# A change to a kernel

A Trainium2 kernel in raw Bass. Each change is traced through the code before it is run; then its result is given, and at the end why.

## The inputs

From the reference program:

~~~python
D_MODEL = 1024
BATCH = 1
SEQ = 256
DEPTH = 1
N_HEADS_ATTN = 8
HEAD_DIM = 64
D_ATTN = N_HEADS_ATTN * HEAD_DIM
Q_BLOCK = 128
D_SSM = D_MODEL // 2
SSM_GROUP = 16
N_SSM_GROUPS = D_SSM // SSM_GROUP
SSM_STATE = 64
DT_MIN = 1e-3
DT_MAX = 1e-1
N_EXPERT_GROUPS = 4
EXPERTS_PER_GROUP = 8
N_EXPERTS = N_EXPERT_GROUPS * EXPERTS_PER_GROUP
TOP_K = 2
D_EXPERT = D_MODEL // 4
D_IN_PROJ = 3 * D_ATTN + N_HEADS_ATTN + D_SSM + 2 * D_MODEL
EPS = 1e-6
NEG_INF = -1e30
DEPTH_2 = 2
N_MIXERS = 2
MEM_LEN = 256
MEM_HEADS = 4
MEM_WIDTH = MEM_HEADS * HEAD_DIM
MIX_WIDTH = D_MODEL - MEM_WIDTH
CONV_WIDTH = 31
MOBA_HEADS = MIX_WIDTH // HEAD_DIM
MOBA_BLOCK = 256
MOBA_TOPK = 3
Q_CHUNK = 64
N_GROUPS = 4
EXPERT_TOPK = 2
D_EXPERT_2 = 512
LN_EPS = 1e-5
DEEPNORM_ALPHA = (2 * DEPTH_2) ** 0.25
DEEPNORM_BETA = (8 * DEPTH_2) ** -0.25
N_CONV_LAYERS = (DEPTH_2 + 1) // 2
N_MOBA_LAYERS = DEPTH_2 // 2
_drawn_inputs = setup_inputs
def setup_inputs(seed=0):
    out = dict(first_inputs(seed))
    for name, value in second_inputs(seed + 1).items():
        if name != "x":
            out[name + "_2"] = value
    return out
def setup_inputs(seed=0):
    import zlib
    import numpy as np
    out = dict(_drawn_inputs(seed))
    spreads = {}
    factors = {'norm_mix_g': 3.116,
     'q_norm_g': 8.0,
     'k_norm_g': 5.363,
     'ssm_A_re': 64.0,
     'ssm_B_re': 3.074,
     'ssm_C_re': 2.871,
     'b_router_group': 12.714,
     'b_router_expert': 14.719,
     'conv_dw_b_2': 5.36,
     'conv_ln_g_2': 74.06,
     'conv_ln_b_2': 71.112,
     'b_rg_2': 7.703,
     'b_re_2': 21.683,
     'norm_ffn_g': 3.304}
    for name, (base, spread) in spreads.items():
        noise = np.random.default_rng([zlib.crc32(name.encode()), seed]).standard_normal(out[name].shape)
        drawn = base * np.exp(spread * noise) if base else spread * noise
        out[name] = __import__('jax').numpy.asarray(drawn.astype(out[name].dtype))
    for name, factor in factors.items():
        out[name] = (out[name] * factor).astype(out[name].dtype)
    return out
~~~

## The kernel

This version passes the check below. Parts that the changes do not touch are left out, as marked.

~~~python
from contextlib import ExitStack
import numpy as np
import concourse.bass as bass
from concourse import mybir
ALU = mybir.AluOpType
ACT = mybir.ActivationFunctionType
AX = mybir.AxisListType
F32 = mybir.dt.float32
I32 = mybir.dt.int32
P = 128
D = 1024
KD = D // P
T = 256
TH = T // P
HD = 64
NE, NG, EPG = 32, 4, 8
# ... lines 17 to 24 left out
NIDS = T + CAPS["e2"]
BLOCK = 32
NJ = 16
NQ = 4
HALF_T = 128
LEVELS = 7
SIGMOID_AT = 4
POOL_LEVELS = 4
KEYS_AT, VALUES_AT = 2, 3
TAPS = 31
# ... lines 35 to 41 stand in the diff
SLOT = 4096
NSLOT = 6
NBUF = 4
NBUF1 = 2
# ... lines 46 to 51 left out
VEC = {}
_n = 0
for _name, _w in (("mix_g", KD), ("qg", 1), ("kg", 1), ("a_re", NJ), ("a_im", NJ), ("log_dt", NJ),
                  ("d_skip", NQ), ("dw_b", MT), ("ln_g", MT), ("ln_b", MT), ("dw_w", MT * TAPS),
# ... lines 56 to 69 left out
def _build(ctx, nc, ins, out):
    def sb(name, shape, dt=F32):
        return ctx.enter_context(nc.sbuf_tensor(name, shape, dt))
    sems = {}
    def flag(name):
        if name not in sems:
            sems[name] = ctx.enter_context(nc.semaphore(name))
        return sems[name]
    space = sb("space", [P, NSLOT * SLOT + 15360])
# ... lines 79 to 81 left out
    x_sb = sb("x_sb", [P, TH, D])
    xT = sb("xT", [P, KD, T])
# ... lines 84 to 87 left out
    ones_row = sb("ones", [P, 2 * P])
    ones = ones_row[:, 0:P]
    before = sb("before", [P, P])
# ... lines 91 to 93 left out
    vec = sb("vec", [P, NVEC])
# ... lines 95 to 101 left out
    small = sb("small", [P, 256])
# ... lines 103 to 107 left out
    def at(off, *dims):
        n = int(np.prod(dims))
        a = arena[:, off:off + n]
        if len(dims) == 1:
            return a
        names = "abcd"[:len(dims)]
        return a.rearrange(f"p ({' '.join(names)}) -> p {' '.join(names)}",
                           **{c: d for c, d in zip(names[:-1], dims[:-1])})
    V = lambda name: vec[:, VEC[name][0]:VEC[name][1]]
    gates = at(0, 16, T)
    h_tok = at(0, TH, D)
# ... lines 119 to 121 left out
    mixedT = at(4096, KD, T)
# ... lines 123 to 128 left out
    yg = at(13312, NQ, T)
    ya = at(14336, 4, T)
    powers = ring[:, 3, :].rearrange("p (c j t) -> p c j t", c=2, j=NJ)
    b_rows = ring[:, 4, 0:1024].rearrange("p (c q s) -> p c q s", c=2, q=NQ)
# ... lines 133 to 152 stand in the diff
    qT3m = at(6144, 2, T)
    xh = at(0, TH, D)
    S = at(2048, 2, TH, P)
    S_half = at(12544, 256).bitcast(mybir.dt.bfloat16).rearrange("p (a h c) -> p a h c", a=2, h=TH)
    hi_mid = xT[:, :, :].rearrange("p k t -> p (k t)").bitcast(mybir.dt.bfloat16).rearrange("p (n h d) -> p n h d", n=2, h=TH)
# ... lines 158 to 161 left out
    xg = at(3328, 2, KD, P)
    sg = at(5376, 512)
    hT = at(5888, 4, P)
    og = at(6400, D)
# ... lines 166 to 208 left out
    rest = (og, tiles["e2"][3][:, 1, :, :].rearrange("p k c -> p (k c)"))
# ... lines 210 to 223 left out
    psum = ctx.enter_context(nc.psum_tensor("psum", [P, 8, 512], F32))
    bank_full = [flag(f"bank_full{b}") for b in range(8)]
    bank_free = [flag(f"bank_free{b}") for b in range(8)]
    plan, uses = {}, [0] * 8
    def use(name, bank):
        plan[name] = (bank, uses[bank])
        uses[bank] += 1
    turn = [0]
    def use2(*name):
        use(name, turn[0] % 2)
        turn[0] += 1
# ... lines 235 to 252 left out
        for th in range(TH):
            use2(w, th)
    use2("f")
    for th in range(TH):
        use2("v", th)
    for w in ("qT", "kT"):
        for th in range(TH):
# ... lines 260 to 271 left out
    for n in range(4):
        use2("res1", n)
    before_rank = {}
    def plan_moe(name):
        for n in range(4):
            use((name + "xT", n), (4, 5, 2, 3)[n] if name == "e3" else 2 + n)
        use((name + "logits",), 6)
        use((name + "count",), 6)
        before_rank[name] = uses[7]
        use((name + "rank",), 7)
    plan_moe("e1")
    before_moe = {"e1": list(uses)}
    use(("memk",), 5)
    use(("memv",), 6)
# ... lines 286 to 297 stand in the diff
    before_moe["e2"] = list(uses)
    plan_turn("x3T", 4)
    use2("qm3")
    for th in range(TH):
        use2("mv1", th)
    for n in range(3):
        use2("mq", n)
    plan_attention("at3m", 4)
    for n in range(3):
        use2("mk", n)
    for th in range(TH):
        use2("mv0", th)
    plan_attention("at3", 12)
    for n in range(4):
        use(("res3", n), (0, 1, 2, 3)[n])
    plan_moe("e3")
    before_moe["e3"] = list(uses)
    def open_bank(pe, *name):
        b, m = plan[name]
        if m:
            pe.wait_ge(bank_free[b], m)
        return b
    def close_bank(ins, *name):
        ins.then_inc(bank_full[plan[name][0]], 1)
    def full(eng, *name):
        b, m = plan[name]
        eng.wait_ge(bank_full[b], m + 1)
        return psum[:, b, :]
    def read_out(ins, *name):
        ins.then_inc(bank_free[plan[name][0]], 1)
    def evacuated(eng, *name):
        b, m = plan[name]
        eng.wait_ge(bank_free[b], m + 1)
# ... lines 331 to 345 left out
    for part, (names, width) in enumerate(zip(STREAM, (3, NSLOT, NSLOT))):
# ... lines 347 to 363 left out
    def load_chunk(sp, c):
        s, _, prior = where[c]
# ... lines 366 to 372 left out
    def chunk(pe, c, inner):
        s, before_, _ = where[c]
        pe.wait_ge(loaded[2 * s], 16 * (before_ + 1))
        return ring[:, s, :].rearrange("p (k n) -> p k n", n=inner)
# ... lines 377 to 390 left out
        return [e + n for n in ("_sel", "_gd", "_d21", "_split") + (() if e == "e1" else ("_rest0", "_rest1", "_parts")) + ("_items",) + (("_tap_col",) if e == "e1" else ())]
    def normed(ln, e):
        return [ln + "_var0", e + "_tok0", ln + "_var1", e + "_tok1a", e + "_tok"]
# ... lines 394 to 400 stand in the diff
        + [f"conv_gate{n}" for n in range(MT)] + ["conv_std", "ln21_std0", "ln21_std1", "e2_ge", "e2_p2", "e2_hi", "gain_T", "e2_mid0", "e2_mid1", "ln22_std0", "x3_0", "ln22_std1", "x3_1",
                                                  "ln31_std0", "ln31_std1", "e3_ge", "e3_p2", "e3_hi", "e3_mid0", "e3_mid1", "ln32_std0", "ln32_std1"],
        "pool": ["ident", "c_zeros", "masks", "alpha_id", "no_sum", "powers_low", "tap_id", "tap_w", "spans"]}
# ... lines 404 to 409 left out
    def after(eng, who, name):
        eng.wait_ge(finished[who], milestones[who].index(name) + 1)
# ... lines 412 to 431 left out
    def _(sp):
        for th in range(TH):
            sp.dma_start(x_sb[:, th, :], ins["x"][th * P:(th + 1) * P, :]).then_inc(flag(f"x_loaded{th}"), 16)
# ... lines 435 to 438 left out
        for jj in range(4):
            r = slice(32 * jj, 32 * jj + 32)
            for c_ in range(2):
                own = ins["b_blk"][c_].rearrange("p (q j) s -> p q j s", q=NQ)[r, :, jj, :]
                sp.dma_start(b_rows[r, c_, :, :], own).then_inc(flag("b_loaded"), 16)
# ... lines 444 to 519 left out
        for th, name in enumerate(("x_final0", "x_final")):
            after(sp, "vec", name)
            sp.dma_start(out[th * P:(th + 1) * P, :], x_sb[:, th, :]).then_inc(flag("stored"), 16)
        sp.wait_ge(flag("stored"), 32)
    @block.gpsimd
    def _(po):
        made = flag("pool_made")
        n = [0]
        def step(ins_):
            n[0] += 1
            ins_.then_inc(made, 1)
            po.wait_ge(made, n[0])
        step(po.memset(ident[:, :], 0.0))
        step(po.affine_select(out=ident[:, :], in_=ident[:, :], compare_op=ALU.not_equal, fill=1.0, base=0,
                              pattern=[[-1, P]], channel_multiplier=1))
# ... lines 535 to 549 left out
        step(po.affine_select(out=before[:, :], in_=before[:, :], compare_op=ALU.is_gt, fill=0.0, base=0,
                              pattern=[[1, P]], channel_multiplier=-1))
        step(po.iota(col_id[:, :], pattern=[[1, NIDS]], base=0, channel_multiplier=0,
                     allow_small_or_imprecise_dtypes=True))
        for c0, first, width in ((0, 2 * BLOCK, BLOCK), (BLOCK, 3 * BLOCK, BLOCK), (2 * BLOCK, 0, 2 * BLOCK)):
# ... lines 555 to 570 left out
        for k in range(POOL_LEVELS):
# ... lines 572 to 579 left out
            step(po.tensor_tensor(pw[:, 0, :, Lk:2 * Lk], t1, t2, ALU.subtract))
# ... lines 581 to 584 left out
        step(po.memset(tap_id[:, :], 0.0))
        for g in range(STACK):
            step(po.affine_select(out=tap_id[:, :], in_=tap_id[:, :], compare_op=ALU.not_equal, fill=1.0, base=-g * BLOCK,
                                  pattern=[[-1, BLOCK]], channel_multiplier=1))
# ... lines 589 to 604 stand in the diff
        mm = pe.matmul
        for name in per_step:
            pe.sem_inc(flag("moe_" + name), SEED)
        for s in used:
            pe.sem_inc(s, SEED)
        for e in ("e1", "e2", "e3"):
            pe.sem_inc(flag(e + "_ovf_pe"), OVF_PE)
        def turn_to_T(name, src, ready=None, which=range(4)):
            for n in which:
# ... lines 614 to 616 left out
                if name in ("x2T", "x3T"):
                    after(pe, ("vec", "act")[kk], f"{name[0:2]}_{th}")
# ... lines 619 to 625 left out
        def to_T(w, cols, name, rhs, K=KD):
            b = open_bank(pe, *name)
            for n, c in enumerate(cols):
                for k in range(K):
                    last = mm(psum[:, b, n * T:(n + 1) * T], w[:, k, c * P:(c + 1) * P], rhs[:, k, :],
                              start=(k == 0), stop=(k == K - 1))
            close_bank(last, *name)
        def to_tok(w, c0, c1, name, th, lhs, k0=0, K=KD, start=True, stop=True, close=True):
            b = open_bank(pe, *name) if start else plan[name][0]
            for k in range(K):
                last = mm(psum[:, b, 0:c1 - c0], lhs[:, k0 + k, th * P:(th + 1) * P], w[:, k, c0:c1],
                          start=(start and k == 0), stop=(stop and k == K - 1))
# ... lines 638 to 644 stand in the diff
                if n < heads:
                    p, th, W = attention_unit(n, causal)
                    banks = [open_bank(pe, name, "score", n, j) for j in range(2)]
                    for j, b in enumerate(banks):
                        r = slice(j * HD, (j + 1) * HD)
                        last = mm(psum[:, b, 0:W], qT[r, p, th * P:(th + 1) * P], kT(p)[r, 0:W], start=True, stop=not forget)
                        if not forget:
                            close_bank(last, name, "score", n, j)
                    if forget:
                        for j, b in enumerate(banks):
# ... lines 655 to 661 stand in the diff
                    p, th, W = attention_unit(m, causal)
                    evacuated(pe, name, "pt", m)
                    b = open_bank(pe, name, "pv", p) if th == 0 else plan[(name, "pv", p)][0]
                    for s in range(W // P):
                        for j in range(2):
                            last = mm(psum[j * HD:(j + 1) * HD, b, th * P:(th + 1) * P], v(s, 2 * p + j),
                                      PT_buf[:, m % 2, j, s * P:(s + 1) * P], start=(s == 0), stop=(s == W // P - 1))
                    if th:
                        close_bank(last, name, "pv", p)
                m = n - LAG
                if 0 <= m < heads:
                    p, th, W = attention_unit(m, causal)
                    b = open_bank(pe, name, "pt", m)
                    attn_wait(pe, name, "probs", m + 1)
                    for j in range(2):
                        for s in range(W // P):
                            last = pe.transpose(psum[:, b, j * T + s * P:j * T + (s + 1) * P],
                                                P_buf[:, buf(m) + j, s * P:(s + 1) * P], ident[:, :])
                    close_bank(last, name, "pt", m)
            for _ in between:
                pass
        def to_T_steps(w, cols, name, rhs, K=KD, at_once=1):
            b = open_bank(pe, *name)
            for n, c in enumerate(cols):
                for k in range(K):
                    last = mm(psum[:, b, n * T:(n + 1) * T], w[:, k, c * P:(c + 1) * P], rhs[:, k, :],
                              start=(k == 0), stop=(k == K - 1))
                    if (n, k) == (len(cols) - 1, K - 1):
                        close_bank(last, *name)
                    if k % at_once == at_once - 1:
                        yield
        def first_tokens(e, tok):
            turn_to_T(e + "xT", tok, (e + "_tok0", None), range(2))
        def residual(name, chunks, lhs, e, tok):
            w = [chunk(pe, c, D) for c in chunks]
            for n in range(4):
                th, hf = n // 2, n % 2
# ... lines 699 to 713 left out
        def moe(e, tok):
# ... lines 715 to 758 left out
            def gather_parts(par, half):
# ... lines 760 to 762 left out
                for k in range(4):
                    cols = slice((4 * half + k) * P, (4 * half + k + 1) * P)
# ... lines 765 to 769 left out
            if e == "e2":
                pe.wait_ge(flag("gain_rows"), 16)
                pe.transpose(psum[:, 5, 0:2 * KD], gain_rows[:, :], ident[0:2 * KD, 0:2 * KD]).then_inc(flag("gain_turned"), 1)
# ... lines 773 to 944 left out
        for th in range(TH):
# ... lines 946 to 1000 left out
        last = mm(psum[0:8, b, 0:T], brow[0:1, 0:8], ones_row[0:1, :], start=False, stop=True)
# ... lines 1002 to 1016 left out
        for th in range(TH):
# ... lines 1018 to 1047 left out
        attention("at1", 8, qT1, lambda p: kT1[:, p, :], lambda s, h: v_tok[:, s, h * HD:(h + 1) * HD], True, True,
                  between=glu_and_ssm())
        for p in range(4):
            evacuated(pe, "at1", "pv", p)
        w = chunk(pe, "pa", D)
        for n in range(4):
            to_T(w, (2 * n, 2 * n + 1), ("pa", n), ya, K=4)
        residual("res1", ("wo0", "wo1"), mixedT, "e1", xh)
        moe("e1", xh)
        turn_to_T("x2T", x_sb)
        wait_T("x2T")
        w = chunk(pe, "c3", 512)
# ... lines 1060 to 1115 stand in the diff
        w = chunk(pe, "m4", 512)
        to_T(w, (2, 3), ("qm3",), xT)
        for th in range(TH):
            to_tok(w, 0, 256, ("mv1", th), th, xT)
        w = chunk(pe, "m0", 512)
        to_T(w, (0, 1), ("mq", 0), xT)
        evacuated(pe, "qm3")
        def more_projections():
            yield from to_T_steps(chunk(pe, "m0", 512), (2, 3), ("mq", 1), xT)
            yield from to_T_steps(chunk(pe, "m1", 512), (0, 1), ("mq", 2), xT)
        attention("at3m", 4, qT3m, lambda p: mem_k[:, p, :], lambda s, h: mem_v[:, s, h * HD:(h + 1) * HD], False,
                  between=more_projections())
        w = chunk(pe, "m1", 512)
        to_T(w, (2, 3), ("mk", 0), xT)
# ... lines 1130 to 1133 left out
        for th in range(TH):
# ... lines 1135 to 1138 left out
        for th in range(TH):
# ... lines 1140 to 1142 left out
        def project_out(n, k, started):
            th, hf = n // 2, n % 2
# ... lines 1145 to 1165 left out
        attention("at3", 12, qT3, lambda p: kT3[:, p, :], lambda s, h: v3[:, s, h * HD:(h + 1) * HD], True,
                  between=first_outputs())
# ... lines 1168 to 1174 left out
    def _(ac):
        act = ac.activation
        chain = flag("act_chain")
        n_chain = [0]
        def step(ins_):
            n_chain[0] += 1
            ins_.then_inc(chain, 1)
            ac.wait_ge(chain, n_chain[0])
        def copy_out(name, dst, src):
            read_out(act(dst, src, ACT.Copy), *name)
        def attention(name, heads, out_T, hooks={}):
            causal = name in ("at1", "at3")
            nbuf, buf = buffers(name)
            LAG = nbuf // 2
            for n in range(heads + LAG + 1):
                if n in hooks:
                    hooks[n]()
                if n < heads:
                    p, th, W = attention_unit(n, causal)
                    attn_wait(ac, name, "logits", n + 1)
                    for j in range(2):
                        k = buf(n) + j
                        act(P_buf[:, k, 0:W], P_buf[:, k, 0:W], ACT.Exp, bias=nmax[:, k:k + 1],
                            accum_out=psums[:, k:k + 1]).then_inc(flag("attn_exp"), 1)
                m = n - LAG
                if 0 <= m < heads:
                    p, th, W = attention_unit(m, causal)
                    src = full(ac, name, "pt", m).rearrange("p (j t) -> p j t", j=2)
                    copy_out((name, "pt", m), PT_buf[:, m % 2, :, 0:W], src[:, :, 0:W])
                m = n - LAG - 1
                if m >= 0 and m % 2:
                    src = full(ac, name, "pv", m // 2)
                    copy_out((name, "pv", m // 2), out_T[:, m // 2, :], src[:, 0:T])
        def moe(e):
# ... lines 1209 to 1212 left out
            def gathered(par):
                act(xg[:, par, 0:4, :], psum[:, 4, :].rearrange("p (k c) -> p k c", k=4), ACT.Copy).then_inc(flag("moe_xgA"), 1)
# ... lines 1215 to 1242 left out
            def step_(u, i):
# ... lines 1244 to 1247 left out
                act(sg[:, 0:FW], psum[:, 5, 0:FW], ACT.Silu).then_inc(flag("moe_silu"), 1)
# ... lines 1249 to 1251 left out
                act(hT[:, 0:F, :], psum[:, 5, 0:FW].rearrange("p (f c) -> p f c", f=F), ACT.Copy).then_inc(flag("moe_hT"), 1)
                moe_wait(ac, e, "down", c(1))
                act(og[:, 0:512], psum[:, 4, :], ACT.Copy).then_inc(flag("moe_outA"), 1)
# ... lines 1255 to 1266 left out
            with ac.If(n > 0):
                with ac.Fori(0, n) as k_:
                    ac.wait_ge(flag(e + "_ovf_pe"), k_ * OVF_PE + (OVF_PE + 2))
                    act(sg[:, 0:FW], psum[:, 5, 0:FW], ACT.Silu).then_inc(flag(e + "_ovf_silu"), 1)
        after(ac, "pool", "ident")
        step(act(table_junk, ident[:, 0:1], ACT.Sqrt))
        for th in range(TH):
# ... lines 1274 to 1279 left out
        def take_T(name, which=(1, 3)):
# ... lines 1281 to 1305 left out
        step(act(f_e, f_abs, ACT.Exp, scale=-1.0))
        step(act(f_l, f_e, ACT.Ln, bias=1.0))
        finish(ac, "act", "f_ln")
        for th in range(TH):
            src = full(ac, "v", th)
            copy_out(("v", th), v_tok[:, th, :], src)
        for th in range(TH):
# ... lines 1313 to 1315 left out
        for th in range(TH):
# ... lines 1317 to 1319 left out
        src = full(ac, "F")
# ... lines 1321 to 1336 left out
        for th in range(TH):
# ... lines 1338 to 1343 left out
            step(act(rms_r[:, th:th + 1], rms_r[:, th:th + 1], ACT.Sqrt, scale=1.0 / D))
# ... lines 1345 to 1350 left out
        after(ac, "vec", "e1_sum")
        for th in range(TH):
            if th:
                after(ac, "vec", "e1_sum1")
            step(act(x_sb[:, th, 512:D], psum[:, 2 * th + 1, :], ACT.Copy))
            finish(ac, "act", f"x2_{th}")
# ... lines 1357 to 1393 stand in the diff
                step(act(ln_r[:, th:th + 1], ln_r[:, th:th + 1], ACT.Sqrt))
                finish(ac, "act", name + f"_std{th}")
                if e:
                    take_T(e + "xT", (2 * th + 1,))
                if name == "ln22":
                    after(ac, "vec", f"ln22_off{th}")
                    step(act(x_sb[:, th, 512:D], psum[:, 2 * th + 1, :], ACT.Identity, bias=ln_off[:, th:th + 1], scale=ln_r[:, th:th + 1]))
                    finish(ac, "act", f"x3_{th}")
        layer_norm("ln21", "e2")
        after(ac, "vec", "e2_tok")
        load_rows(3)
        moe("e2")
        layer_norm("ln22")
        for n in (1, 3):
            src = full(ac, "x3T", n).rearrange("p (k t) -> p k t", k=4)
            for k in range(4):
                last = act(xT[:, 4 + k, (n // 2) * P:(n // 2 + 1) * P], src[:, k, :], ACT.Identity,
                           bias=gain_T[:, 1, 4 + k:5 + k], scale=gain_T[:, 0, 4 + k:5 + k])
            read_out(last, "x3T", n)
        for th in range(TH):
# ... lines 1414 to 1419 left out
        for th in range(TH):
# ... lines 1421 to 1430 left out
    def _(ve):
        chain = flag("vec_chain")
        n_chain = [0]
        tt, ts, stt = ve.tensor_tensor, ve.tensor_scalar, ve.scalar_tensor_tensor
        def step(ins_):
            n_chain[0] += 1
            ins_.then_inc(chain, 1)
            ve.wait_ge(chain, n_chain[0])
        def counted(ins_):
            n_chain[0] += 1
            ins_.then_inc(chain, 1)
            return n_chain[0]
        def tell(name):
            finish(ve, "vec", name)
# ... lines 1445 to 1448 left out
        def rows_over(a, n):
            return a.unsqueeze(1).broadcast_to([P, n, a.shape[1]])
        def take_T(name, scale=None, which=range(4)):
# ... lines 1452 to 1461 left out
        def attention(name, heads, op, scalar, causal, hooks={}):
            nbuf, buf = buffers(name)
            for n in range(heads + 1):
                if n in hooks:
                    hooks[n]()
                if n < heads:
                    p, th, W = attention_unit(n, causal)
                    for j in range(2):
                        full(ve, name, "score", n, j)
                    b, k = plan[(name, "score", n, 0)][0], buf(n)
                    if n >= nbuf:
                        full(ve, name, "pt", n - nbuf)
                    dst, src = P_buf[:, k:k + 2, 0:W], psum[:, b:b + 2, 0:W]
                    if name == "at1":
                        for j in range(2):
                            read_out(stt(out=dst[:, j, :], in0=src[:, j, :], scalar=scalar(2 * p + j, th), in1=mask[:, th, 0:W],
                                         op0=op, op1=ALU.add), name, "score", n, j)
                    else:
                        if causal:
                            ins_ = stt(out=dst, in0=src, scalar=scalar(2 * p, th), in1=rows_over(mask[:, th, 0:W], 2), op0=op, op1=ALU.add)
                        else:
                            ins_ = ts(dst, src, scalar(2 * p, th), None, op)
                        read_out(ins_, name, "score", n, 0)
                        evacuated(ve, name, "score", n, 0)
                        ve.sem_inc(bank_free[b + 1], 1)
                m = n - 1
                if m >= 0:
                    attn_wait(ve, name, "exp", m + 1)
                    km = buf(m)
                    inverted = counted(ve.reciprocal(precip[:, km:km + 2], psums[:, km:km + 2]))
                if n < heads:
                    for j in range(2):
                        evacuated(ve, name, "score", n, j)
                    ve.tensor_reduce(nmax[:, k:k + 2], dst, AX.X, ALU.max, negate=True).then_inc(flag("attn_logits"), 1)
                if m >= 0:
                    Wm = attention_unit(m, causal)[2]
                    ve.wait_ge(chain, inverted)
                    for j in range(2):
                        ts(P_buf[:, km + j, 0:Wm], P_buf[:, km + j, 0:Wm], precip[:, km + j:km + j + 1], None, ALU.mult).then_inc(flag("attn_probs"), 1)
        def stats(n, src=None):
            th, hf = n // 2, n % 2
            step(ve.bn_stats(bn6[:, th, hf, :], x_sb[:, th, hf * 512:(hf + 1) * 512] if src is None else src))
        def add_half(name, n, alpha):
            th, hf = n // 2, n % 2
# ... lines 1506 to 1577 left out
        def split_pairs():
# ... lines 1579 to 1585 left out
            ve.wait_ge(chain, n)
            step(ve.tensor_copy(split[:, 0, :], r_choice))
        def moe(e):
# ... lines 1589 to 1631 left out
            own = rank[:, :, 0:NE]
# ... lines 1633 to 1721 left out
            step(ts(first_slot, first_slot, r_caps[:, 0:1], -float(T), ALU.add, ALU.add))
            step(tt(there, r_pos[:, NE - 1:NE].broadcast_to([P, I]), col_id[:, 0:I], ALU.is_gt))
            step(tt(first_slot, first_slot, there, ALU.mult))
            step(ts(first_slot, first_slot, float(T), None, ALU.add))
# ... lines 1726 to 1731 left out
            step(ve.tensor_copy(ovf[:, 0:2 * NOVF + 1], r_list[:, 0:2 * NOVF + 1]))
            tell(e + "_items")
            if e == "e1":
                taps = V("dw_w").rearrange("p (n k) -> p n k", n=MT)
# ... lines 1736 to 1742 stand in the diff
                for n in range(1, STEPS[e]):
                    if n == VALUES_AT:
                        src = full(ve, "memv")
                        read_out(ve.tensor_copy(mem_v[:, :, :], src.rearrange("p (a t) -> p a t", a=2)), "memv")
# ... lines 1747 to 1754 left out
            with ve.If(n > 0):
                moe_wait(ve, e, "scattered", STEPS[e])
                with ve.Fori(0, n) as k_:
                    ve.wait_ge(ovp, k_ * OVF_PE + OVF_PE)
                    for x in range(X):
# ... lines 1760 to 1763 left out
                        tt(s3, rows_over(col_id[:, bass.ds(item, CAP)], TH), rank_x, ALU.is_equal).then_inc(ovv, 1)
# ... lines 1765 to 1778 left out
        for th in range(TH):
# ... lines 1780 to 1797 left out
        step(stt(out=sc(7), in0=sc(6), scalar=-TWO_PI_HI, in1=s_th, op0=ALU.mult, op1=ALU.add))
        step(stt(out=sc(7), in0=sc(6), scalar=-TWO_PI_LO, in1=sc(7), op0=ALU.mult, op1=ALU.add))
        step(ts(sc(5), sc(7), SIN_MAX, -SIN_MAX, ALU.min, ALU.max))
        step(stt(out=sc(6), in0=sc(5), scalar=-1.0, in1=sc(5), op0=ALU.mult, op1=ALU.min))
# ... lines 1802 to 1804 left out
        for k in range(LEVELS):
# ... lines 1806 to 1808 left out
            ve.wait_ge(chain, n)
# ... lines 1810 to 1831 left out
        for c_ in range(2):
# ... lines 1833 to 1840 left out
            ve.wait_ge(chain, n)
        after(ve, "pool", "powers_low")
        for k in range(POOL_LEVELS, LEVELS):
# ... lines 1844 to 1852 left out
            ve.wait_ge(chain, n0)
            counted(tt(powers[:, 0, :, Lk:2 * Lk], p1, p2, ALU.subtract))
            ve.wait_ge(chain, n1)
            step(tt(powers[:, 1, :, Lk:2 * Lk], p3, p4, ALU.add))
        carry = ssm_s[:, 12:16, 0:4]
        def ssm_states(q):
# ... lines 1859 to 1864 left out
            for half in range(2):
# ... lines 1866 to 1872 left out
                ve.wait_ge(chain, n0)
                counted(tt(w_[:, 0, :, :], tmp[:, 0, :, :], zs[:, 0, :, :], ALU.add))
                ve.wait_ge(chain, n1)
# ... lines 1876 to 1884 left out
                ve.wait_ge(chain, n)
# ... lines 1886 to 1888 left out
                ve.wait_ge(chain, n0)
                counted(tt(w_[:, 0, :, :], tmp[:, 0, :, :], w_[:, 0, :, :], ALU.subtract))
                ve.wait_ge(chain, n1)
# ... lines 1892 to 1910 left out
        for th in range(TH):
# ... lines 1912 to 1914 left out
        src = full(ve, "f")
        read_out(ve.tensor_copy(f_raw, src[0:8, 0:T]), "f")
        evacuated(ve, "f")
        step(stt(out=f_abs, in0=f_raw, scalar=-1.0, in1=f_raw, op0=ALU.mult, op1=ALU.max))
# ... lines 1919 to 1921 left out
        for th in range(TH):
# ... lines 1923 to 1926 left out
        step(stt(out=f_log, in0=f_raw, scalar=0.0, in1=f_l, op0=ALU.min, op1=ALU.subtract))
# ... lines 1928 to 1956 left out
        for n in range(4):
            src = full(ve, "pa", n).rearrange("p (a t) -> p a t", a=2)
            read_out(tt(mix_tmp, src, gates[:, 2 * n:2 * n + 2, :], ALU.mult), "pa", n)
# ... lines 1960 to 1967 left out
        for th in range(TH):
            if th:
                rest_ready("e1")
# ... lines 1971 to 2024 stand in the diff
        sum_stats("ln22", 0, 1)
        rest_ready("e2")
        sum_stats("ln22", 2)
        for th in range(TH):
# ... lines 2029 to 2031 left out
            step(ts(ln_off[:, th:th + 1], bn2[:, th, 0:1], ln_r[:, th:th + 1], -1.0, ALU.mult, ALU.mult))
            tell(f"ln22_off{th}")
            step(ts(x_sb[:, th, 0:512], psum[:, 2 * th, :], ln_r[:, th:th + 1], ln_off[:, th:th + 1], ALU.mult, ALU.add))
            tell(f"x3_{th}")
# ... lines 2036 to 2041 left out
        src = full(ve, "qm3").rearrange("p (a t) -> p a t", a=2)
# ... lines 2043 to 2049 left out
        for r, op in enumerate((ALU.mult, ALU.add)):
            for th in range(TH):
                last = counted(tt(x_sb[:, th, :], x_sb[:, th, :], rows[:, r, :], op))
            ve.wait_ge(chain, last)
# ... lines 2054 to 2062 left out
        for th in range(TH):
# ... lines 2064 to 2087 left out
def _layout(a):
# ... lines 2089 to 2099 left out
    for n in range(3):
        cols = [cw[:, c + P * (2 * n + m):c + P * (2 * n + m + 1)] for m in range(2) for c in (0, MIX)]
# ... lines 2102 to 2153 left out
~~~

## The check

Each version is built for the chip and then run in the instruction-level simulator with its race detector on. The run must end, and the outputs must be finite and agree with the reference within bounds. A version can fail by a data race, a semaphore race, a deadlock, NaN or inf, wrong values, a read of memory that it has not written, or a refusal by the build. The simulator fills memory that was never written with NaN and refuses most reads of bytes that still belong to an earlier tile.

## Change 1, to the kernel above

~~~diff
--- before.py
+++ after.py
@@ -35,7 +35,7 @@
 MIX = 768
 MT = MIX // P
 PAD = TAPS - 1
-VEC_TILES = 2
+HEAD_TILES = 4
 STACK = 4
 WINDOWS = (TAPS + STACK) // STACK
 SPAN = T + STACK * (WINDOWS - 1)
@@ -133,20 +133,24 @@
     c_cols = ring[:, 4, 1024:2048].rearrange("p (c j n) -> p c j n", c=2, j=NJ)
     PT_buf = sb("PT_buf", [P, 2, 2, T])
     P_buf = rows[:, :, :].rearrange("p a (b t) -> p (a b) t", b=4)
-    gatez = at(0, MT, T)
-    hpad = at(2048, MT, PAD + T)
-    conv = at(3840, MT, T)
-    sq = at(5376, MT, T)
-    stat = at(6912, 4, T)
-    qT2 = at(8192, 2, T)
+    conv = at(0, MT, T)
+    qT2 = at(1536, 2, T)
+    memT2 = at(2048, 2, T)
+    gatez = at(2560, 2, T)
+    stat = at(2560, 4, T)
+    hpad = at(3584, 3, T)
+    spans = at(4608, 4 * STACK, SPAN)
+    sq = at(4608 + 2 * STACK * SPAN, MT, T)
+    convT2 = at(9216, MT, T)
     yT = at(9216, KD, T)
-    tap_w = at(11264, MT - VEC_TILES, STACK, WINDOWS, BLOCK)
+    tap_w = at(9216, MT, STACK, WINDOWS, BLOCK)
     tap_id = sb("tap_id", [P, BLOCK])
-    tap_col = sb("tap_col", [P, MT - VEC_TILES, STACK, WINDOWS])
-    spans = [at(5376, 9, SPAN), at(9216, 5, SPAN), at(1536, 1, SPAN), at(8704, 1, SPAN)]
-    span_at = [a[:, n, :] for a in spans for n in range(a.shape[1])]
+    tap_col = sb("tap_col", [P, MT, STACK, WINDOWS])
+    eps = small[:, 14:15]
     def stacked(n, m):
-        return span_at[(n - VEC_TILES) * STACK + m]
+        return spans[:, n % 4 * STACK + m, :]
+    def mixed2(k):
+        return convT2[:, k, :] if k < MT else memT2[:, k - MT, :]
     qT3 = at(0, MT, T)
     kT3 = at(3072, MT, T)
     v3 = at(4608, TH, MIX)
@@ -286,12 +290,13 @@
     plan_turn("x2T", 4)
     use(("qm2",), 4)
     for n in range(MT):
-        use(("conv", n), (0, 1, 2, 3, 6, 7)[n])
+        use(("conv", n), n % 2)
     plan_attention("at2", 4)
-    for n in range(VEC_TILES, MT, 2):
-        use2("depthwise", n)
-    use2("mean")
-    use2("var")
+    for n, bank in ((0, 6), (2, 7), (4, 6), (5, 7)):
+        use(("depthwise", n), bank)
+    use(("head_mean",), 0)
+    use(("mean",), 1)
+    use(("var",), 0)
     for n in range(4):
         use(("res2", n), 2 + n)
     plan_moe("e2")
@@ -394,7 +399,7 @@
     milestones = {
         "vec": ["x_ms0", "h_tok0", "x_ms1", "h_tok1", "ssm_adt", "ssm_angle", "ssm_powers2", "ssm_state0",
                 "ssm_state1", "qk_ms", "f_abs", "qk_tok", "logf"] + [f"ssm_state{n}" for n in range(2, 2 * NQ)] + ["y_ssm", "x1_0", "x1_1", "x1_ms0", "e1_tok0", "x1_2", "x1_3", "x1_ms1", "e1_tok1a", "e1_tok"] + moe_steps("e1")
-        + ["e1_sum", "x2_0", "e1_sum1", "x2_1"] + [f"glu_in{n}" for n in range(MT)] + ["conv_done", "conv_off0", "conv_off2", "conv_off4", "conv_var"]
+        + ["e1_sum", "x2_0", "e1_sum1", "x2_1"] + [f"glu_in{n}" for n in range(MT)] + ["conv_off0", "conv_off2", "conv_off4", "conv_off5", "conv_var"]
         + normed("ln21", "e2") + moe_steps("e2") + ["e2_sum", "ln22_var0", "ln22_off0", "x3_0", "ln22_var1", "ln22_off1", "x3_1"] + normed("ln31", "e3") + moe_steps("e3")
         + ["e3_sum", "ln32_var0", "x_final0", "ln32_var1", "x_final"],
         "act": ["x_sq0", "x_rms0", "x_sq1", "x_rms1", "ssm_dt", "ssm_mag", "ssm_sin", "qk_rms", "f_ln", "x1_sq0", "x1_rms0", "x1_sq1", "x1_rms1", "e1_ge", "e1_p2", "x2_0", "x2_1"]
@@ -589,16 +594,15 @@
         finish(po, "pool", "tap_id")
         after(po, "vec", "e1_tap_col")
         full(po, "memv")
-        for tile in range(MT - VEC_TILES):
+        for tile in range(MT):
             step(po.tensor_tensor(tap_w[:, tile, :, :, :].rearrange("p m k c -> p (m k) c"),
                                   tap_id[:, :].unsqueeze(1).broadcast_to([P, STACK * WINDOWS, BLOCK]),
                                   tap_col[:, tile, :, :].rearrange("p m k -> p (m k)").unsqueeze(2).broadcast_to([P, STACK * WINDOWS, BLOCK]),
                                   ALU.mult))
         finish(po, "pool", "tap_w")
         po.wait_ge(flag("moe_sum_ready"), 1)
-        for a in spans:
-            for cols in (slice(0, PAD), slice(SPAN - STACK, SPAN)):
-                step(po.memset(a[:, :, cols], 0.0))
+        for cols in (slice(0, PAD), slice(SPAN - STACK, SPAN)):
+            step(po.memset(spans[:, :, cols], 0.0))
         finish(po, "pool", "spans")
     @block.tensor
     def _(pe):
@@ -638,7 +642,7 @@
             if close:
                 close_bank(last, *name)
             return last
-        def attention(name, heads, qT, kT, v, causal, forget=False, between=iter(())):
+        def attention(name, heads, qT, kT, v, causal, forget=False, between=iter(()), fill=lambda n: 4):
             nbuf, buf = buffers(name)
             LAG = nbuf // 2
             for n in range(heads + LAG + 1):
@@ -655,7 +659,7 @@
                             r = slice(j * HD, (j + 1) * HD)
                             last = mm(psum[:, b, 0:W], head_sel[r, 2 * p + j, :], nF[r, 0:W], start=False, stop=True)
                             close_bank(last, name, "score", n, j)
-                for _ in range(4):
+                for _ in range(fill(n)):
                     next(between, None)
                 m = n - LAG - 1
                 if m >= 0:
@@ -1060,56 +1064,78 @@
         to_T(w, (0, 1), ("qm2",), xT)
         def conv_in(n):
             w = chunk(pe, f"c{n // 2}", 512)
-            to_T(w, (2 * (n % 2), 2 * (n % 2) + 1), ("conv", n), xT)
-        for n in range(MT):
-            conv_in(n)
+            yield from to_T_steps(w, (2 * (n % 2), 2 * (n % 2) + 1), ("conv", n), xT, KD, 2)
+        def depthwise(n):
+            pe.wait_ge(flag("stacked"), (n + 1) * STACK * STACK // 2)
+            pe.wait_ge(flag("stacked_too"), (n + 1) * STACK * STACK // 2)
+            b = plan[("depthwise", n - 1)][0] if n in (1, 3) else open_bank(pe, "depthwise", n)
+            half = n % 2 if n < HEAD_TILES else 0
+            for k in range(WINDOWS):
+                for m in range(STACK):
+                    last = mm(psum[m * BLOCK:(m + 1) * BLOCK, b, half * T:(half + 1) * T], tap_w[:, n, m, k, :],
+                              stacked(n, m)[:, k * STACK:k * STACK + T], start=(k == 0), stop=(k == WINDOWS - 1))
+            if n not in (0, 2):
+                close_bank(last, "depthwise", n if n >= HEAD_TILES else n - 1)
+        def convolution():
+            for n in range(MT):
+                yield from conv_in(n)
+                if n == 2:
+                    after(pe, "pool", "tap_w")
+                if n >= 2:
+                    depthwise(n - 2)
+                    yield
         evacuated(pe, "qm2")
         evacuated(pe, "memk")
         evacuated(pe, "memv")
-        def depthwise():
-            after(pe, "pool", "tap_w")
-            for n in range(VEC_TILES, MT):
-                for name in ("stacked", "stacked_too"):
-                    pe.wait_ge(flag(name), (n - VEC_TILES + 1) * STACK * STACK // 2)
-                b = plan[("depthwise", n - 1)][0] if n % 2 else open_bank(pe, "depthwise", n)
-                for k in range(WINDOWS):
-                    for m in range(STACK):
-                        last = mm(psum[m * BLOCK:(m + 1) * BLOCK, b, n % 2 * T:(n % 2 + 1) * T], tap_w[:, n - VEC_TILES, m, k, :],
-                                  stacked(n, m)[:, k * STACK:k * STACK + T], start=(k == 0), stop=(k == WINDOWS - 1))
-                    if n % 2 and k == WINDOWS - 1:
-                        close_bank(last, "depthwise", n - 1)
-                    yield
         attention("at2", 4, qT2, lambda p: mem_k[:, p, :], lambda s, h: mem_v[:, s, h * HD:(h + 1) * HD], False,
-                  between=depthwise())
-        for n in range(VEC_TILES, MT, 2):
-            evacuated(pe, "depthwise", n)
-        after(pe, "vec", "conv_done")
+                  between=convolution(), fill=lambda n: 2 if n < 4 else 4)
+        for p in range(2):
+            evacuated(pe, "at2", "pv", p)
+        w2o = [chunk(pe, c, D) for c in ("w2o0", "w2o1")]
+        def project_mem(n):
+            th, hf = n // 2, n % 2
+            b = open_bank(pe, "res2", n)
+            for k in (6, 7):
+                mm(psum[:, b, :], mixed2(k)[:, th * P:(th + 1) * P], w2o[1][:, k % 4, hf * 512:(hf + 1) * 512],
+                   start=(k == MT), stop=False)
+        def sums(name, src, ks):
+            b = plan[name][0]
+            for k in ks:
+                last = mm(psum[:, b, 0:T], ones[:, :], src[:, k, :], start=(k == 0), stop=(k in (HEAD_TILES - 1, MT - 1)))
+            return last
+        evacuated(pe, "depthwise", 0)
+        evacuated(pe, "depthwise", 2)
+        open_bank(pe, "head_mean")
+        close_bank(sums(("head_mean",), conv, range(HEAD_TILES)), "head_mean")
+        depthwise(4)
+        project_mem(0)
+        depthwise(5)
+        project_mem(1)
+        project_mem(2)
+        after(pe, "vec", "conv_off0")
+        after(pe, "vec", "conv_off2")
         b = open_bank(pe, "mean")
         for k in range(MT):
+            if k >= HEAD_TILES:
+                after(pe, "vec", f"conv_off{k}")
             last = mm(psum[:, b, 0:T], ones[:, :], conv[:, k, :], start=(k == 0), stop=(k == MT - 1))
         close_bank(last, "mean")
+        project_mem(3)
         b = open_bank(pe, "var")
         for k in range(MT):
-            if k % 2 == 0:
-                pe.wait_ge(flag("conv_sq"), k // 2 + 1)
+            pe.wait_ge(flag("conv_sq"), (1, 1, 2, 2, 3, 4)[k])
             last = mm(psum[:, b, 0:T], ones[:, :], sq[:, k, :], start=(k == 0), stop=(k == MT - 1))
         close_bank(last, "var")
-        for p in range(2):
-            evacuated(pe, "at2", "pv", p)
-        w = [chunk(pe, c, D) for c in ("w2o0", "w2o1")]
-        for ks in (range(MT, KD), range(MT)):
-            for n in range(4):
-                th, hf = n // 2, n % 2
-                if ks[0] == 0 and n == 3:
-                    first_tokens("e2", x_sb)
-                b = open_bank(pe, "res2", n) if ks[0] else plan[("res2", n)][0]
-                for k in ks:
-                    if ks[0] == 0 and n == 0:
-                        pe.wait_ge(flag("conv_out"), k + 1)
-                    last = mm(psum[:, b, :], yT[:, k, th * P:(th + 1) * P], w[k // 4][:, k % 4, hf * 512:(hf + 1) * 512],
-                              start=(k == MT), stop=(k == MT - 1))
-                if ks[0] == 0:
-                    close_bank(last, "res2", n)
+        for n in range(4):
+            th, hf = n // 2, n % 2
+            if n == 3:
+                first_tokens("e2", x_sb)
+            for k in range(MT):
+                if n == 0:
+                    pe.wait_ge(flag("conv_out"), k + 1)
+                last = mm(psum[:, plan[("res2", n)][0], :], mixed2(k)[:, th * P:(th + 1) * P],
+                          w2o[k // 4][:, k % 4, hf * 512:(hf + 1) * 512], start=False, stop=(k == MT - 1))
+            close_bank(last, "res2", n)
         moe("e2", x_sb)
         turn_to_T("x3T", x_sb)
         wait_T("x3T")
@@ -1357,37 +1383,46 @@
         take_T("x2T")
         def stack_taps(n):
             after(ac, "vec", f"glu_in{n}")
+            if n >= 4:
+                full(ac, "depthwise", 0)
             for m in (0, 1):
                 for g in range(STACK):
                     width = min(T, SPAN - PAD + g)
                     act(stacked(n, m)[g * BLOCK:(g + 1) * BLOCK, PAD - g:PAD - g + width],
-                        hpad[m * BLOCK:(m + 1) * BLOCK, n, PAD:PAD + width], ACT.Copy).then_inc(flag("stacked"), 1)
+                        hpad[m * BLOCK:(m + 1) * BLOCK, n % 3, 0:width], ACT.Copy).then_inc(flag("stacked"), 1)
         def conv_gate(n):
             full(ac, "conv", n)
-            step(act(gatez[:, n, :], psum[:, plan[("conv", n)][0], T:2 * T], ACT.Sigmoid))
+            if n >= 2:
+                after(ac, "vec", f"glu_in{n - 2}")
+            step(act(gatez[:, n % 2, :], psum[:, plan[("conv", n)][0], T:2 * T], ACT.Sigmoid))
             finish(ac, "act", f"conv_gate{n}")
-        for n in range(MT):
-            conv_gate(n)
-            if n == VEC_TILES:
-                after(ac, "pool", "spans")
-            if n >= VEC_TILES:
-                stack_taps(n)
-        attention("at2", 4, yT[:, MT:KD, :])
-        for n in range(VEC_TILES, MT, 2):
+        def take_depthwise(n):
             src = full(ac, "depthwise", n)
-            for x in range(2):
+            for x in range(2 if n < HEAD_TILES else 1):
                 last = act(conv[:, n + x, :], src[:, x * T:(x + 1) * T], ACT.Identity, bias=V("dw_b")[:, n + x:n + x + 1])
             read_out(last, "depthwise", n)
+        def first_taps():
+            after(ac, "pool", "spans")
+            stack_taps(0)
+        attention("at2", 4, memT2, {4: lambda: conv_gate(0), 5: first_taps, 6: lambda: conv_gate(1)})
+        stack_taps(1)
+        for n in range(2, MT):
+            conv_gate(n)
+            stack_taps(n)
+            if n == 4:
+                take_depthwise(0)
+        take_depthwise(2)
         load_rows(1)
-        for n in range(0, MT, 2):
+        for n in (0, 2, 4, 5):
             after(ac, "vec", f"conv_off{n}")
-            act(sq[:, n:n + 2, :], conv[:, n:n + 2, :], ACT.Square).then_inc(flag("conv_sq"), 1)
+            cols = slice(n, n + 2 if n < HEAD_TILES else n + 1)
+            act(sq[:, cols, :], conv[:, cols, :], ACT.Square).then_inc(flag("conv_sq"), 1)
         after(ac, "vec", "conv_var")
-        step(act(stat[:, 1, :], stat[:, 1, :], ACT.Sqrt))
+        step(act(stat[:, 1, :], stat[:, 1, :], ACT.Sqrt, bias=eps))
         finish(ac, "act", "conv_std")
         for n in range(MT):
             ac.wait_ge(flag("conv_norm"), n + 1)
-            act(yT[:, n, :], conv[:, n, :], ACT.Silu, bias=V("ln_b")[:, n:n + 1], scale=V("ln_g")[:, n:n + 1]).then_inc(flag("conv_out"), 1)
+            act(convT2[:, n, :], conv[:, n, :], ACT.Silu, bias=V("ln_b")[:, n:n + 1], scale=V("ln_g")[:, n:n + 1]).then_inc(flag("conv_out"), 1)
         def layer_norm(name, e=None):
             for th in range(TH):
                 after(ac, "vec", name + f"_var{th}")
@@ -1736,7 +1771,7 @@
                 step(ve.memset(tap_col[:, :, :, :], 0.0))
                 for g in range(STACK):
                     for m in range(STACK):
-                        own = taps[m * BLOCK:(m + 1) * BLOCK, VEC_TILES:MT, g:TAPS:STACK]
+                        own = taps[m * BLOCK:(m + 1) * BLOCK, :, g:TAPS:STACK]
                         last_ = counted(ve.tensor_copy(tap_col[g * BLOCK:(g + 1) * BLOCK, :, m, 0:own.shape[2]], own))
                 ve.wait_ge(chain, last_)
                 tell("e1_tap_col")
@@ -1971,54 +2006,59 @@
             step(ve.tensor_copy(x_sb[:, th, 0:512], psum[:, 2 * th, :]))
             tell(f"x2_{th}")
         take_T("x2T")
-        ve.memset(hpad[:, :, 0:PAD], 0.0)
+        step(ve.memset(eps, 1e-5))
         src = full(ve, "qm2").rearrange("p (a t) -> p a t", a=2)
         read_out(ve.tensor_copy(qT2, src), "qm2")
-        tap = flag("conv_tap")
-        dw = V("dw_w")
         def glu_in(n):
             after(ve, "act", f"conv_gate{n}")
             src = full(ve, "conv", n)
-            read_out(tt(hpad[:, n, PAD:PAD + T], src[:, 0:T], gatez[:, n, :], ALU.mult), "conv", n)
+            if n >= 3:
+                ve.wait_ge(flag("stacked"), (n - 2) * STACK * STACK // 2)
+            read_out(tt(hpad[:, n % 3, :], src[:, 0:T], gatez[:, n % 2, :], ALU.mult), "conv", n)
             evacuated(ve, "conv", n)
             tell(f"glu_in{n}")
         def stack_taps(n):
+            if n >= 4:
+                full(ve, "depthwise", 0)
             for m in (2, 3):
                 for g in range(STACK):
                     width = min(T, SPAN - PAD + g)
                     ve.tensor_copy(stacked(n, m)[g * BLOCK:(g + 1) * BLOCK, PAD - g:PAD - g + width],
-                                   hpad[m * BLOCK:(m + 1) * BLOCK, n, PAD:PAD + width]).then_inc(flag("stacked_too"), 1)
-        for n in range(VEC_TILES):
+                                   hpad[m * BLOCK:(m + 1) * BLOCK, n % 3, 0:width]).then_inc(flag("stacked_too"), 1)
+        attention("at2", 4, ALU.mult, lambda h, th: HD ** -0.5, False)
+        after(ve, "pool", "spans")
+        for n in range(MT):
             glu_in(n)
-        after(ve, "pool", "spans")
-        for k in range(TAPS):
-            if k % 7 == 0 and k:
-                glu_in(VEC_TILES + k // 7 - 1)
-                stack_taps(VEC_TILES + k // 7 - 1)
-            for n in range(VEC_TILES):
-                w = dw[:, n * TAPS + k:n * TAPS + k + 1]
-                if k:
-                    ve.wait_ge(tap, VEC_TILES * (k - 1) + n + 1)
-                    stt(out=conv[:, n, :], in0=hpad[:, n, k:k + T], scalar=w, in1=conv[:, n, :], op0=ALU.mult, op1=ALU.add).then_inc(tap, 1)
-                else:
-                    ts(conv[:, n, :], hpad[:, n, 0:T], w, V("dw_b")[:, n:n + 1], ALU.mult, ALU.add).then_inc(tap, 1)
-        attention("at2", 4, ALU.mult, lambda h, th: HD ** -0.5, False)
-        ve.wait_ge(tap, VEC_TILES * TAPS)
-        tell("conv_done")
+            stack_taps(n)
+        m_head, m_rest, rstd, m_sq = (stat[:, n, :] for n in (0, 2, 1, 3))
+        src = full(ve, "head_mean")
+        read_out(ts(m_head, src[:, 0:T], 1.0 / (HEAD_TILES * P), None, ALU.mult), "head_mean")
+        evacuated(ve, "head_mean")
+        for n in range(0, HEAD_TILES, 2):
+            step(tt(conv[:, n:n + 2, :], conv[:, n:n + 2, :], rows_over(m_head, 2), ALU.subtract))
+            tell(f"conv_off{n}")
+        for n in range(HEAD_TILES, MT):
+            src = full(ve, "depthwise", n)
+            read_out(stt(out=conv[:, n, :], in0=src[:, 0:T], scalar=V("dw_b")[:, n:n + 1], in1=m_head, op0=ALU.add, op1=ALU.subtract),
+                     "depthwise", n)
+            evacuated(ve, "depthwise", n)
+            tell(f"conv_off{n}")
         src = full(ve, "mean")
-        read_out(ts(stat[:, 0, :], src[:, 0:T], 1.0 / MIX, None, ALU.mult), "mean")
+        read_out(ts(m_rest, src[:, 0:T], 1.0 / MIX, None, ALU.mult), "mean")
         evacuated(ve, "mean")
-        for n in range(0, MT, 2):
-            step(tt(conv[:, n:n + 2, :], conv[:, n:n + 2, :], rows_over(stat[:, 0, :], 2), ALU.subtract))
-            tell(f"conv_off{n}")
+        step(tt(m_sq, m_rest, m_rest, ALU.mult))
         src = full(ve, "var")
-        read_out(ts(stat[:, 1, :], src[:, 0:T], 1.0 / MIX, 1e-5, ALU.mult, ALU.add), "var")
+        read_out(stt(out=rstd, in0=src[:, 0:T], scalar=1.0 / MIX, in1=m_sq, op0=ALU.mult, op1=ALU.subtract), "var")
         evacuated(ve, "var")
         tell("conv_var")
+        ve.wait_ge(flag("conv_sq"), 4)
+        for n in range(0, MT, 2):
+            last = counted(tt(conv[:, n:n + 2, :], conv[:, n:n + 2, :], rows_over(m_rest, 2), ALU.subtract))
         after(ve, "act", "conv_std")
-        step(ve.reciprocal(stat[:, 1, :], stat[:, 1, :]))
+        step(ve.reciprocal(rstd, rstd))
+        ve.wait_ge(chain, last)
         for n in range(MT):
-            tt(conv[:, n, :], conv[:, n, :], stat[:, 1, :], ALU.mult).then_inc(flag("conv_norm"), 1)
+            tt(conv[:, n, :], conv[:, n, :], rstd, ALU.mult).then_inc(flag("conv_norm"), 1)
         residual_norm("res2", "ln21", 1, "e2")
         moe("e2")
         sum_ready("e2")
~~~

### Trace

1. The hunks in order:
   - Constants: `VEC_TILES` goes, `HEAD_TILES = 4` arrives.
   - Arena layout: `conv`, `qT2`, `memT2`, `gatez`, `stat`, `hpad`, `spans`, `sq`, `convT2`, `tap_w`; also `tap_col` and `eps`.
   - Bank plan: conv on banks 0/1, depthwise on 6/7, head_mean and var on 0, mean on 1.
   - Milestones: `conv_done` goes, `conv_off5` arrives.
   - Pool: six `tap_w` tiles, 16 span rows cleared.
   - PE: `fill`, the `convolution` generator, `project_mem`, sums, res2.
   - ACT: hooks inside at2, `stack_taps`, squares, `bias=eps`.
   - Vector: `tap_col` over all tiles, glu after at2, shifted mean and variance.

2. Layout in floats. WINDOWS = 35//4 = 8 and SPAN = 256+28 = 284.
   - conv 0..1536, qT2 ..2048, memT2 ..2560, gatez 2560..3072, stat 2560..3584, hpad 3584..4352.
   - spans 4608..9152 (16*284 = 4544).
   - sq starts at 4608+2272 = 6880 and ends at 8416.
   - convT2 9216..10752. tap_w 9216+6144 = 15360, exactly the end that 11264+4096 had.
   - Live overlaps to test: stat/gatez, sq/spans, convT2/tap_w. `tap_col` grows by 64 floats per partition, which is small.

3. Does pool overwrite live e1 data? `tap_w` is written after `full(po, "memv")` and now also covers 9216..11264. The printed e1 buffers are xh 0..2048, S 2048..2560, xg 3328..5376, sg, hT and og up to 7424, all below it. The span memsets do touch xg (row 0 at 4608), sg, hT and og, but follow `moe_sum_ready`. Remaining arena names and that flag's increment are left out.

4. Bank order. Conv is planned before at2 but is now issued during it, which is sound only if at2 avoids banks 0 and 1. The plan helper is left out. The earlier code issued depthwise through `use2` (banks 0/1) within at2 while planning it after at2, so at2 taking banks 0/1 would have broken those counts. The turn counter formerly advanced 2+2 = 4 here and now 0, so its parity is unchanged.

5. Can a depthwise on 6/7 be issued before at2 finishes there? `buffers` is left out; NBUF 4 gives LAG 2 and trips n=0..6. `P_buf` and the hook at 6 fit that. Each conv_in has 16 matmuls, 8 yields. The fills are 4*2 + 3*4 = 20. conv 0 closes at n=3, conv 1 at n=5, and conv 2 is half done at n=6. depthwise(0) comes after yield 24, in the final drain, after every at2 matmul. Its `open_bank` also waits for the bank.

6. Deadlock among the three engines, first trips.
   - ACT n=4 `conv_gate(0)` needs conv 0, closed at PE n=3. PE n=4 then needs only probs 3 and PT evacuated at ACT n=3.
   - ACT n=5 `first_taps` needs glu_in0. Vector reaches it after its attention, which needs exp 4 from ACT n=3, then the pool's spans, which do not depend on this work.
   - PE n=5 puts conv 1 in bank 1 and does pt 3. ACT n=6 `conv_gate(1)` finds it full.
   - PE n=6 opens bank 0 for conv 2 after glu_in(0) frees it, then does pv 3, which ACT n=6 reads.
   No circle there.

7. Middle and last trips.
   - ACT stack 1, gate 2, stack 2; PE depthwise(0) waits 8 and 8, which are the 2*4 copies of each engine; then conv 3 waits glu_in(1).
   - depthwise(1) waits 16 and closes the name ("depthwise", 0).
   - conv 4, gate 4, glu_in(4) with stacked >= 16. `stack_taps(4)` needs `full(..., "depthwise", 0)`, already issued before conv 4.
   - depthwise(2) waits 24, conv 5 waits glu_in(3), depthwise(3) waits 32 and closes ("depthwise", 2).
   - Tiles 4 and 5 wait 40 and 48.
   Each wait has its increment ahead of it.

8. Ring reuse. hpad slot n%3: glu_in(3) overwrites slot 0 after `stacked` >= 8, so ACT has read it. Vector's own reads come earlier in its strict FIFO queue, with later completed instructions waited on through `evacuated`. gatez slot n%2: `conv_gate(n)` waits `glu_in{n-2}`. Span slots n%4: tiles 4/5 wait for the closing matmul of depthwise(1); the Trainium skill page "TensorE: Matmul & The Clock Gate" states that matmuls complete in program order. Every reused slot has its wait.

9. Span contents without the pad in hpad. g=0 has width 254 and fills 30..284; g=2 width 256 fills 28..284; g=3 width 256 fills 27..283. Column 283 of g=3 was cleared and meets a zero tap. Tap 4k+g at column t+4k gives x[t+4k+g-30]. A second use overwrites the same columns, so the zeros remain. `own` has shape [32, 6, 8 or 7] and fits `tap_col`.

10. PSUM groups. The page "PSUM — Partial Sum Buffer" says a starting matmul clears only written-bits over its bank and quadrants. depthwise(1) starts in half 1 only after depthwise(0) finished half 0. res2 groups stay open, but each has its own bank 2..5, and no other start enters those banks before `stop`. The restart is `start=False`, so mem and conv parts add.

11. Does sq destroy spans? It covers rows 8 and up, tiles 2 and 3. It is written after conv_off0, which follows head_mean, issued after depthwise(3). depthwise(4), (5) read rows 0..7, ending at 6880. Disjoint.

12. Mean and variance. m_head = sum/512 is subtracted from tiles 0..3 and, in the stt with the bias, from 4 and 5. m_rest = sum/768; rstd input = sumsq/768 - m_rest^2, then Sqrt with eps. The last subtraction removes m_rest. Algebra agrees, and the shift keeps cancellation mild. Waits (1,1,2,2,3,4) match the four squares. Is conv overwritten while still read? Vector waits `full(ve, "var")`, behind the mean matmuls, and `conv_sq` >= 4 for ACT. stat row 0 overwrites gatez after glu_in(5) is evacuated. m_sq is stepped; the final multiply waits `last` and the reciprocal.

13. eps is stepped by vector before conv_var, which ACT waits for. Other users of small column 14 are left out. The stt has one PSUM input, and bias is a [P,1] operand: legal.

14. convT2 lies over tap_w tiles 0 and 1. Silu follows conv_norm, which follows depthwise(5) and var. memT2 is read by project_mem after both pv evacuations. `load_rows(1)` overwrites P_buf after pt 3 was read. Milestone order glu_in0..5, off0, 2, 4, 5, var matches the tells. Ring slot release for c0..c2 and w2o is left out.

15. Weighing: no printed line gives a fault. The riskiest access is the restacking of tiles 4 and 5 over span rows still needed by tiles 0 and 1, closed by `full(ac, "depthwise", 0)` and its vector twin. Residual risk sits in unseen buffers at 9216..11264, small column 14 and ring release. The forecast is that the version will pass.

Verdict before the run: it passes the check (chance of passing: 80 in 100).

### Result

The version passed the check. It also gave the right result on a Trainium2 chip.

## Why change 1 passed

A near version failed with a data race:

~~~text
RaceCondition: Single-core race (core 0)
WRITE(space) without proper synchronization with prior op READ(space) which is PE instruction #1801, but this WRITE is only synchronized with PE instructions through #1800.
Prior Instruction I-3814 :  PE Matmult wait:S[bank_free6]>=19 out=[dt.float32@psum_set+3072:[[4096, 32], [1, 256]]] in=[dt.float32@space_set+29184:[[39936, 128], [1, 256]], dt.float32@space_set+37888:[[39936, 128], [1, 32]]] start_tensor_calc=True stop_tensor_calc=False tile_size=(128, 32) tile_position=(0, 0) 
[cut]
~~~

From that version to this one:

~~~diff
--- before.py
+++ after.py
@@ -141,6 +141,6 @@
     hpad = at(3584, 3, T)
     spans = at(4608, 4 * STACK, SPAN)
-    sq = at(4608, MT, T)
-    convT2 = at(6144, MT, T)
+    sq = at(4608 + 2 * STACK * SPAN, MT, T)
+    convT2 = at(9216, MT, T)
     yT = at(9216, KD, T)
     tap_w = at(9216, MT, STACK, WINDOWS, BLOCK)
~~~

The riskiest reuse is `sq` over the span rows. The first `act(sq[:, cols, :], conv[:, cols, :], ACT.Square)` waits only for `conv_off0`. That tell follows `head_mean`, whose matmuls are queued just before `depthwise(4)`. So the first square may run while tiles 4 and 5 still read rows 0 to 7, floats 4608 to 6880. `sq = at(4608 + 2 * STACK * SPAN, MT, T)` starts at 6880 and ends at 8416, inside rows of tiles 2 and 3. Their matmuls come before `head_mean`, and matmuls complete in program order (the TensorE skill page).

The near version had `sq = at(4608, MT, T)`. The message gives the reader: 29184 - 24576 = 4608 is span row 0, 37888 - 24576 = 13312 is `tap_w` tile 4, and 3072 is bank 6. That is the first matmul of `depthwise(4)`, #1801. Synchronization through #1800 fits the last `head_mean` matmul. The writer is not named; likely it is the first Square, into 4608 to 5120. The `convT2` line is not needed for this pair: its write follows `var`, queued after `depthwise(5)`.

The rule, from code and message: a write needs a wait covering the last reader of its bytes on each other engine.

The trace in hindsight. The forecast was right. Step 11 decided it: it put `sq` at row 8 and kept it apart from the rows 0 to 7 that `depthwise(4)` and `depthwise(5)` read. Step 3's list leaves out `S_half`, at 12544 to 12800, inside `tap_w` before and after the change; its uses are not printed. Steps 3, 4, 5, 13 and 14 rested in part on left-out lines: the `moe_sum_ready` increment, at2's banks, `buffers`, small column 14 and ring release. The pass shows no fault from these in the checked run; it does not print them.

To carry over. When scratch is laid over a multi-slot buffer, find the exact matmul that the writer's wait covers, and check that any readers queued after it use only slots outside the scratch range.
